# A change to a kernel

A Trainium2 kernel in raw Bass. Each change is traced through the code before it is run; then its result is given, and at the end why.

## The inputs

From the reference program:

~~~python
D_MODEL = 1024
BATCH = 1
SEQ = 256
DEPTH = 2
GRID_W = 64
CTX_LEN = 256
HEAD_DIM = 64
ROPE_THETA = 10000.0
NORM_EPS = 1e-6
NEG_INF = -1e30
SWA_HEADS = 8
SWA_KV_HEADS = 2
WINDOW = 128
BLOCK = 128
RWKV_HEADS = 8
RWKV_WIDTH = RWKV_HEADS * HEAD_DIM
DECAY_LORA = 64
AAA_LORA = 64
GATE_LORA = 128
RWKV_GN_EPS = 64e-5
DIFF_HEADS = 4
DIFF_V_DIM = 2 * HEAD_DIM
DIFF_SUBLN_EPS = 1e-5
N_BRANCHES = 3
D_FF = 2816
N_EXPERTS = 8
TOP_K = 2
D_FF_EXPERT = 3584
MOE_BLOCK = 128
N_DENSE = (DEPTH + 1) // 2
N_MOE = DEPTH // 2
SWA_Q = SWA_HEADS * HEAD_DIM
SWA_KV = SWA_KV_HEADS * HEAD_DIM
RWKV_SPLITS = (RWKV_WIDTH, RWKV_WIDTH, RWKV_WIDTH, DECAY_LORA, DECAY_LORA, AAA_LORA, AAA_LORA, GATE_LORA)
RWKV_COLS = 3 * RWKV_WIDTH + 2 * DECAY_LORA + 2 * AAA_LORA + GATE_LORA
DIFF_QK = DIFF_HEADS * 2 * HEAD_DIM
DIFF_V = DIFF_HEADS * DIFF_V_DIM
IN_SPLITS = (SWA_Q, SWA_KV, SWA_KV, RWKV_COLS, DIFF_QK, DIFF_QK, DIFF_V, N_BRANCHES * D_MODEL)
~~~

The reference program's inputs, by name, type and shape:

~~~text
x: float32 [1, 256, 1024]
c: float32 [1, 1024]
ctx: float32 [1, 256, 1024]
c_ctx: float32 [1024]
ada_w: float32 [2, 1024, 6144]
ada_b: float32 [2, 6144]
pre_mix_g: float32 [2, 1024]
post_mix_g: float32 [2, 1024]
pre_ffn_g: float32 [2, 1024]
post_ffn_g: float32 [2, 1024]
w_in: float32 [2, 1024, 7296]
swa_sink: float32 [2, 8]
rwkv_mu_prev: float32 [2, 1920]
rwkv_mu_next: float32 [2, 1920]
rwkv_w0: float32 [2, 2, 512]
rwkv_w_up: float32 [2, 2, 64, 512]
rwkv_a0: float32 [2, 2, 512]
rwkv_a_up: float32 [2, 2, 64, 512]
rwkv_g_up: float32 [2, 128, 512]
rwkv_k_k: float32 [2, 512]
rwkv_k_a: float32 [2, 512]
rwkv_r_k: float32 [2, 8, 64]
rwkv_lnx_g: float32 [2, 512]
rwkv_lnx_b: float32 [2, 512]
diff_lambda: float32 [2, 4, 64]
diff_subln_g: float32 [2, 128]
proj_swa: float32 [2, 512, 1024]
proj_rwkv: float32 [2, 512, 1024]
proj_diff: float32 [2, 512, 1024]
w_out: float32 [2, 1024, 1024]
ffn_w_gate: float32 [1, 1024, 2816]
ffn_w_up: float32 [1, 1024, 2816]
ffn_w_down: float32 [1, 2816, 1024]
router_w: float32 [1, 1024, 8]
moe_w_gate: float32 [1, 8, 1024, 3584]
moe_w_up: float32 [1, 8, 1024, 3584]
moe_w_down: float32 [1, 8, 3584, 1024]
~~~

## The kernel

This version passes the check below. Parts that the changes do not touch are left out, as marked.

~~~python
import math
from contextlib import ExitStack
import numpy as np
import concourse.bass as bass
from concourse import mybir
D = 1024
T = 512
SEQ = 256
KT = D // 128
HD = 64
CH = 64
NCH = T // CH
# ... lines 13 to 42 left out
        axis, half, i = q // 32, (q % 32) // 16, q % 16
# ... lines 44 to 82 left out
    def __init__(self, banks, full, free):
        self.banks, self.full, self.free = banks, full, free
        self.made = self.taken = self.due = 0
        self.jobs = {}
        self.starts = {}
# ... lines 88 to 90 left out
        self.taken = self.starts[name]
    def claim(self):
        self.due = max(0, self.made - len(self.banks) + 1)
        return self.banks[self.made % len(self.banks)]
    def done(self, name=None):
        self.made += 1
        self.jobs[name] = self.made
    def take(self):
        self.taken += 1
        return self.banks[(self.taken - 1) % len(self.banks)]
class Stream:
    def __init__(self, chunks, sems, slots):
        assert len(sems) == len(slots)
        self.chunks, self.sems, self.slots = chunks, sems, slots
        self.in_count = []
        total = [0] * len(sems)
        for n, parts in enumerate(chunks):
            total[n % len(sems)] += 16 * len(parts)
            self.in_count.append(total[n % len(sems)])
        self.arrived = 0
        self.released = []
    def landed(self):
        return self.sems[self.arrived % len(self.sems)], self.in_count[self.arrived]
    def arrive(self):
        self.arrived += 1
        return self.slots[(self.arrived - 1) % len(self.slots)]
# ... lines 117 to 129 stand in the diff
    def __call__(self, sem, k=1):
        self.n[sem.name] = self.n.get(sem.name, 0) + k
        return self.n[sem.name]
def trunk(nc, io, out):
# ... lines 134 to 139 left out
    with ctx:
        def sb(name, shape, dt=f32):
            return ctx.enter_context(nc.sbuf_tensor(name, shape, dt))
        def sem(name):
            return ctx.enter_context(nc.semaphore(name))
        HT = sb("HT", [128, KT, T])
        AT = sb("AT", [128, KT, T])
        SLOTS, SLOT = 3, 4096
        WR = sb("WR", [128, SLOTS, SLOT])
# ... lines 149 to 158 left out
        cvec = sb("cvec", [128, 32])
        sink8, cv2 = cvec[:, 8:16], cvec[:, 16:20]
        RS = sb("RS", [128, 2, T])
# ... lines 162 to 169 left out
        AR_W = 21064
        ar = sb("ar", [128, AR_W])
# ... lines 172 to 178 left out
        eye, perm, swap, blk, ones = tb("eye"), tb("perm"), tb("swap"), tb("blk"), tb("ones")
        masks = tb("masks").rearrange("p (m d c) -> p m d c", m=8, d=2)
        stacked = tb("stacked").rearrange("p (d c) -> p d c", d=2)
        def area(at, n, w=T):
            return ar[:, at:at + n * w].rearrange("p (n w) -> p n w", n=n)
# ... lines 184 to 188 left out
        HTf = HT[:, :, :].rearrange("p k t -> p (k t)")
        tail = [ar[:, TR0 + i * 512:TR0 + i * 512 + 512] for i in range(8)]
        Sst, bonus_tmp = tail[0], tail[7]
        kbb = tail[1].rearrange("p (n q w) -> p n q w", n=2, q=4)
        BK = [ar[:, TR0 + 1024:TR0 + 2048].rearrange("p (q w) -> p q w", q=8),
              RS[:, :, :].rearrange("p i t -> p (i t)").rearrange("p (q w) -> p q w", q=8)]
        E1, E2, E3 = tail[6], tail[4], tail[5]
        MV = HTf[:, 0:3072].rearrange("p (b n w) -> p b n w", b=2, n=3)
# ... lines 197 to 203 stand in the diff
        sgt = [HTf[:, 0:512], HTf[:, 512:1024]]
        onesw = HTf[:, 1024:1024 + CH]
        first_rows = [ar[:, 16384 + 512 * i:16896 + 512 * i] for i in range(2)]
        early_rows = [ar[:, 4096 + 512 * i:4608 + 512 * i] for i in range(2)]
        input_rows = HTf[:, 3584:4096]
        Qs, Qd = area(0, 4), area(2048, 4)
        Ks = area(4096, 2)
        Kd = area(5120, 4)
# ... lines 212 to 217 left out
        SQd = area(13824, 4)
# ... lines 219 to 224 left out
        MO = area(4096, KT)
        SQ = area(8192, KT)
        HM = {"mix": area(15872, KT), "ffn": area(0, KT)}
# ... lines 228 to 230 left out
        logit_cols = ar[:, 14592:14611]
        shift_rows = ar[:, 14624:14752]
# ... lines 233 to 239 stand in the diff
        WIDE = (512, 384)
        hidm = (area(8192, NB, WIDE[0]), area(9728, NB, WIDE[1]))
# ... lines 242 to 251 left out
        H = T // 2
        token_sums4 = ar[:, 0:4096].rearrange("p (i k t) -> p i k t", i=4, k=4)
        weight_sums4 = [y[:, :, :].rearrange("p i t -> p (i t)").rearrange("p (i k n) -> p i k n", i=4, k=4)
# ... lines 255 to 260 stand in the diff
        down_sums = [x[:, 0:11 * 128].rearrange("p (k n) -> p k n", k=11) for x in (YAf, YBf, ar[:, 4096:5504])]
# ... lines 262 to 268 left out
        banks = [ctx.enter_context(nc.psum_tensor(f"bank{i}", [128, 512], f32))[:, :] for i in range(8)]
        A = Ring(banks[0:3], sem("a_full"), sem("a_free"))
        V_ = Ring(banks[3:6], sem("v_full"), sem("v_free"))
        S = Ring(banks[6:8], sem("s_full"), sem("s_free"))
        SC = Ring([banks[0], banks[1], banks[2], banks[6]], sem("scores_full"), sem("scores_free"))
        PT = Ring(banks[5:6], sem("turned_full"), sem("turned_free"))
        PV = Ring([banks[4][:, 0:128]], sem("values_full"), sem("values_free"))
        GA = Ring(banks[7:8], sem("gate_full"), sem("gate_free"))
        PR = Ring(banks[3:4], sem("projection_full"), sem("projection_free"))
        AE = Ring(banks[6:7], sem("ahead_rows_full"), sem("ahead_rows_free"))
        TE = Ring(banks[7:8], sem("ahead_turned_full"), sem("ahead_turned_free"))
        A2 = Ring(banks[0:3], sem("a2_full"), sem("a2_free"))
        V2 = Ring(banks[3:6], sem("v2_full"), sem("v2_free"))
        S2 = Ring(banks[6:8], sem("s2_full"), sem("s2_free"))
        half_done = [sem("gate_half_products"), sem("up_half_products")]
        half_copied = [sem("gate_halves_copied"), sem("up_halves_copied")]
        half_added = [sem("gate_halves_added"), sem("up_halves_added")]
# ... lines 286 to 297 stand in the diff
                      lambda i, k: hidden_sums[i][k])
# ... lines 299 to 316 left out
        hm_ready = sem("residual_products_ready")
# ... lines 318 to 323 left out
        to_pe_a = sem("act_to_pe")
        to_pe_v = sem("vector_to_pe")
        to_act = sem("vector_to_act")
# ... lines 327 to 406 left out
        W = Stream(chunks, w_in, [WR[:, i, :] for i in range(SLOTS)])
        last = [WR[:, (len(chunks) - i) % SLOTS, :] for i in (3, 2, 1)]
# ... lines 409 to 412 left out
        landed, arrive, release = W.landed, W.arrive, W.release
# ... lines 414 to 432 left out
        marks = {}
# ... lines 434 to 437 left out
        def _(pe):
            seen = Seen()
            pe.wait_ge(vectors_in, 16)
            def mm(o, lhsT, rhs, first, last):
                return pe.matmul(o, lhsT, rhs, start=first, stop=last)
            def ada_product(l, j, A=A):
                first = l == 0 and j < 4
                if first:
                    pe.wait_ge(*E.landed())
                    w = E.arrive().rearrange("p (k n) -> p k n", k=KT)
                else:
                    pe.wait_ge(*landed())
                    w = arrive().rearrange("p (k n) -> p k n", k=KT)
                bank = A.claim()
                pe.wait_ge(A.free, A.due)
                for k in range(KT):
                    g = k % 4
                    last = mm(bank[32 * g:32 * g + 32, :], silc[:, k, :], w[:, k, :], k < 4, k >= 4)
                last.then_inc(A.full, 1)
                A.done(("ada", l, j))
                if not first:
                    release(A)
            def ada_turn(l, j, ring=S, A=A):
                pe.wait_ge(A.free, A.jobs[("ada", l, j)])
                bank = ring.claim()
                pe.wait_ge(ring.free, ring.due)
                for i in range(4):
                    last = mm(bank[:, 2 * i:2 * i + 2], ada_rows(l, j)[:, 128 * i:128 * i + 128], tb("sums")[:, 0:2], True, True)
                last.then_inc(ring.full, 1)
                ring.done(("turn", l, j))
# ... lines 468 to 544 left out
            def spread(name, c0, i=0):
                pe.wait_ge(diag_ready, seen(diag_ready))
                bank = S.claim()
# ... lines 548 to 553 stand in the diff
                    pe.wait_ge(ring.free, ring.due)
                    for k in range(KT):
                        if first and i == 0:
                            pe.wait_ge(at_ready, seen(at_ready))
                        last = mm(bank[:, c0:T], w[:, k, 128 * i:128 * i + 128], (AT if src is None else src)[:, k, c0:T], k == 0,
                                  k == KT - 1)
                    last.then_inc(ring.full, 1)
                    ring.done((tag, i))
                    if beside:
                        beside(i)
# ... lines 564 to 800 left out
            def beside_queries(l, i):
# ... lines 802 to 804 left out
                else:
# ... lines 806 to 812 stand in the diff
                last.then_inc(V_.full, 1)
                V_.done(("rope", l, n))
            def attention_inputs(l):
                c0 = C0s[l]
                w8 = lambda w, n: w[:, 0:KT * n].rearrange("p (k n) -> p k n", k=KT)
                pe.wait_ge(*landed())
# ... lines 819 to 834 left out
# ... lines 835 to 849 stand in the diff
# ... lines 850 to 853 left out
                pe.wait_ge(*landed())
                w = w8(arrive(), 512)
                for b in range(4):
# ... lines 857 to 862 left out
                    if b == 0:
                        rope(l, 8)
                        ada_turn(l, 8)
                    elif b < 3:
# ... lines 867 to 872 stand in the diff
# ... lines 873 to 888 left out
            def attention(l):
                its = items(l)
# ... lines 891 to 981 left out
                pe.wait_ge(SC.free, SC.made)
# ... lines 983 to 989 stand in the diff
                    merge_gate(l, 2, j, w, 4)
# ... lines 991 to 1001 stand in the diff
                pe.wait_ge(*landed())
                w = arrive().rearrange("p (k n) -> p k n", k=4)
                for j in range(KT):
                    merge_proj(l, 2, j, w[:, :, 128 * j:128 * j + 128])
# ... lines 1006 to 1012 stand in the diff
                    if n == 0 and l == 1:
                        shift_products()
                    if n == 1 and l == 1:
# ... lines 1016 to 1022 stand in the diff
                            at = landed()
                            pe.wait_ge(*at)
# ... lines 1025 to 1030 left out
                    pe.wait_ge(OUT.added, 12)
                for j in range(2 if l else 0):
                    pe.wait_ge(*landed())
# ... lines 1034 to 1040 left out
                ada_product(l, 11)
# ... lines 1042 to 1089 stand in the diff
                f1, f2 = slice(0, 128), slice(128, 256)
                old, new = slice(0, H), slice(H, T)
                sums = weight_sums4[q % 2]
                def product(out, lhs, rhs, opened=False):
                    for k in range(4):
                        last = pe.matmul(out, lhs(k), rhs(k), start=not opened and k == 0, stop=k == 3, skip_group_check=opened)
                    last.then_inc(half_done[g], 1)
                if c == 0:
                    ring = (A, V_)[g]
                    pe.wait_ge(ring.free, ring.made)
# ... lines 1100 to 1128 left out
            def ffn(l):
# ... lines 1130 to 1146 left out
                for j in range(1, FT // 2):
# ... lines 1148 to 1151 left out
                    if j == EARLY[0]:
                        pe.wait_ge(S.free, S.made)
# ... lines 1154 to 1161 left out
                pe.wait_ge(hid_ready, 3 * (FT // 2 - 1))
# ... lines 1163 to 1169 stand in the diff
                        at = landed()
                        if f == 0:
                            pe.wait_ge(*at)
# ... lines 1173 to 1283 left out
                def beside(e, name, s_, c):
                    if (name, s_) == ("gate", 0) and e and c in (1, 2):
                        combine(e - 1, c - 1)
                    if (name, s_, c) == ("up", 0, 0) and e < NE - 1:
                        gather(e + 1)
                    if (name, s_, c) == ("up", 0, 1):
                        weights_turned(e)
                    if (name, s_) == ("gate", 1) and c in (1, 2):
                        hidden_turned(e, 2 * c - 2)
                        hidden_turned(e, 2 * c - 1)
# ... lines 1294 to 1373 left out
        def _(act):
# ... lines 1375 to 1383 left out
            def f(out, in_, func, **k):
                return act.activation(out, in_, func, **k)
            def free(ins, name=None):
                ins.then_inc(A.free, 1)
                if name is not None:
                    marks[name] = A.taken
# ... lines 1390 to 1406 left out
            def shifts(c0, m, tiles=range(KT)):
                for k in tiles:
                    for s in range(c0 // SEQ, 2):
                        act.wait_ge(at_scaled, seen(at_scaled))
                        ins = f(AT[:, k, SEQ * s:SEQ * s + SEQ], AT[:, k, SEQ * s:SEQ * s + SEQ], ACT.Identity,
                                bias=mods[:, m + k, s:s + 1])
                    a(ins, at_ready)
            def ada():
# ... lines 1415 to 1417 left out
                act.wait_ge(S.free, S.jobs[("sums", "first")])
                token_root(root2, sums[:, :, 0])
# ... lines 1420 to 1425 stand in the diff
                act.wait_ge(V_.free, V_.jobs[("low", l, 0)])
# ... lines 1427 to 1494 left out
            def group_root(l, j):
# ... lines 1496 to 1498 left out
                if j:
                    act.wait_ge(to_act, seen(to_act))
                free(f(RS[:, 0, c0:T], bank[:, c0:T], ACT.Sqrt, bias=cvec[:, 1:2]), ("gnroot", l, j))
            def attention_inputs(l):
                c0 = C0s[l]
# ... lines 1504 to 1512 stand in the diff
# ... lines 1513 to 1515 left out
                    if n == 8:
                        act.wait_ge(to_act, seen(to_act))
# ... lines 1518 to 1524 left out
            def attention(l):
                its = items(l)
                c0 = C0s[l]
                for n in range(len(its) + 1):
                    if n < len(its):
                        kind, u, qb = its[n]
# ... lines 1531 to 1551 left out
                    if n < len(its):
                        for b, j in beside_units(l, n, KT - 1):
# ... lines 1554 to 1557 left out
                            f(sgb[:, j % 2, c0:T], bank[:, c0:T], ACT.Sigmoid).then_inc(GA.free, 1)
                            marks[("sgb", l, b, j)] = GA.taken
            def gate(l, b, j, out):
# ... lines 1561 to 1564 left out
            def merge(l):
                c0 = C0s[l]
                for j in range(4):
# ... lines 1568 to 1600 stand in the diff
                if which == "ffn":
                    halves_out(DOWN, AT, lambda k: down_squares[k % 2], down_part)
# ... lines 1603 to 1612 left out
            def ffn(l):
# ... lines 1614 to 1690 left out
        def _(dve):
# ... lines 1692 to 1694 left out
            def v(ins, s=None, wait=True):
                s = s or chain[0]
                own[s.name] = own.get(s.name, 0) + 1
                ins.then_inc(s, 1)
                if wait:
                    dve.wait_ge(s, own[s.name])
# ... lines 1701 to 1712 left out
            def ada_turned(l, j, ring=S):
                bank = ring.take()
                dve.wait_ge(ring.full, ring.taken)
                TT(mods[:, 4 * j:4 * j + 4, :], bank[:, 0:8].rearrange("p (i s) -> p i s", s=2),
                   V(l, "ada_b")[:, 4 * j:4 * j + 4].unsqueeze(2).to_broadcast([128, 4, 2]), ALU.add).then_inc(ring.free, 1)
# ... lines 1718 to 1779 left out
            def products(c0, which, old):
# ... lines 1781 to 1814 stand in the diff
# ... lines 1815 to 1936 left out
            def last_norm():
# ... lines 1938 to 1941 left out
                for k in range(KT):
# ... lines 1943 to 1948 stand in the diff
# ... lines 1949 to 2150 left out
            def recurrence_output(l):
                c0 = C0s[l]
                dve.wait_ge(V_.free, V_.taken)
# ... lines 2154 to 2159 stand in the diff
                    vf(TT(YA[:, j, c0:T], YA[:, j, c0:T], bank[:, c0:T], ALU.subtract))
# ... lines 2161 to 2164 left out
                for j in range(4):
                    y = YA[:, j, c0:T]
                    dve.wait_ge(A.free, marks[("gnroot", l, j)])
# ... lines 2168 to 2172 left out
            def attention_inputs(l):
# ... lines 2174 to 2178 left out
                def rope(n):
                    x = rope_tiles[n]
                    bank = V_.take()
                    dve.wait_ge(V_.full, V_.taken)
                    v(TT(rtmp[:, 0, 0:SEQ], bank[:, 0:SEQ], sn, ALU.mult))
# ... lines 2184 to 2195 stand in the diff
                    vf(dve.tensor_copy(Vt[:, b, 128:640], bank[:, :]), wait=False)
# ... lines 2197 to 2211 left out
            def attention(l):
# ... lines 2213 to 2250 left out
                def empty(n):
                    kind, u, qb = its[n]
# ... lines 2253 to 2255 left out
                    dve.tensor_copy((YA if kind == "s" else YC)[:, u, qc], bank).then_inc(PV.free, 1)
                for n in range(len(its) + 2):
                    if n == len(its) // 2:
                        dve.wait_ge(lam_out, seen(lam_out))
                        v(STT(cvec[:, 6:7], cvec[:, 4:5], LAM[l], cvec[:, 5:6], ALU.add, ALU.subtract))
                    if n < len(its):
                        maxima(n)
                    if 1 <= n <= len(its):
                        normalise(n - 1)
                    if n >= 2:
                        empty(n - 2)
                    if 1 <= n <= len(its):
                        for b, j in beside_units(l, n - 1, 11):
                            bank = PR.take()
                            dve.wait_ge(GA.free, marks[("sgb", l, b, j)])
                            dve.wait_ge(PR.full, PR.taken)
                            if b == 1:
                                TT(MG[:, j, c0:T], sgb[:, j % 2, c0:T], bank[:, c0:T], ALU.mult).then_inc(PR.free, 1)
                            else:
                                v(TT(mtmp[:, c0:T], sgb[:, j % 2, c0:T], bank[:, c0:T], ALU.mult))
                                TT(MG[:, j, c0:T], MG[:, j, c0:T], mtmp[:, c0:T], ALU.add).then_inc(PR.free, 1)
# ... lines 2277 to 2283 stand in the diff
                vf(TT(MG[:, j, c0:T], MG[:, j, c0:T], mtmp[:, c0:T], ALU.add))
            def merge(l):
                c0 = C0s[l]
                dve.wait_ge(PV.free, PV.taken)
# ... lines 2288 to 2298 stand in the diff
                    sum_weights(1)
                    output_weights(OUT, 0)
                for j in range(KT):
                    merged(l, 2, j, sgd8[:, j, :])
# ... lines 2303 to 2309 stand in the diff
                    v(TT(t[:, 1], MG[:, 4:8, H:T], t[:, 0], ALU.subtract), OUT.tokens_ready)
                    v(TT(t[:, 2], MG[:, 4:8, H:T], MG[:, 0:4, H:T], ALU.subtract), OUT.tokens_ready, wait=False)
                    v(TT(t[:, 3], MG[:, 4:8, 0:H], t[:, 1], ALU.subtract), OUT.tokens_ready, wait=False)
# ... lines 2313 to 2591 left out
~~~

## The check

Each version is built for the chip and then run in the instruction-level simulator with its race detector on. The run must end, and the outputs must be finite and agree with the reference within bounds. A version can fail by a data race, a semaphore race, a deadlock, NaN or inf, wrong values, a read of memory that it has not written, or a refusal by the build. The simulator fills memory that was never written with NaN and refuses most reads of bytes that still belong to an earlier tile.

## Change 1, to the kernel above

~~~diff
--- before.py
+++ after.py
@@ -117,13 +117,15 @@
     def release(self, ring):
         self.released.append((ring.full, ring.made))
 class Halved:
-    def __init__(self, sem, name, K, reuse, raw, weight_sum, half, token_sum):
-        self.K, self.reuse = K, reuse
+    def __init__(self, sem, name, K, reuse, copies, raw, weight_sum, half, token_sum, tokens_ready=None):
+        self.K, self.reuse, self.copies = K, reuse, copies
         self.raw, self.weight_sum, self.half, self.token_sum = raw, weight_sum, half, token_sum
         self.done, self.copied = sem(name + "_half_products"), sem(name + "_halves_copied")
-        self.added, self.squared = sem(name + "_halves_added"), sem(name + "_squares_ready")
-        self.weights_ready, self.tokens_ready = sem(name + "_weight_sums_ready"), sem(name + "_token_sums_ready")
+        self.added, self.ready = sem(name + "_halves_added"), sem(name + "_tiles_ready")
+        self.weights_ready = sem(name + "_weight_sums_ready")
+        self.tokens_ready = tokens_ready or sem(name + "_token_sums_ready")
         self.weights, self.banks = {}, {}
+        self.x_read = lambda p: (self.ready, 2 * p + 2)
 class Seen:
     def __init__(self):
         self.n = {}
@@ -197,7 +199,7 @@
         LTs = [HTf[:, 3072 + 512 * b:3584 + 512 * b] for b in range(2)]
         CC = ar[:, TR0 + 8 * 512:TR0 + 8 * 512 + 8 * CW].rearrange("p (q w) -> p q w", q=8)
         assert TR0 + 8 * 512 + 8 * CW <= AR_W
-        tmpO = tail[0:2]
+        tmpO = [HTf[:, 0:512], HTf[:, 512:1024]]
         thw, wdin, adin, gdin, sgd = tail[0:5]
         thw1, adin1 = HTf[:, 1536:2048], HTf[:, 2048:2560]
         kktmp = [HTf[:, 2560:3072], HTf[:, 3072:3584], tail[5], tail[6]]
@@ -233,7 +235,7 @@
         shift_logits = ar[:, 14752:14760]
         rwt = ar[:, 20992:20992 + KT * NE].rearrange("p (k e) -> p k e", k=KT)
         sgb = rtmp
-        sgd8 = area(15872, KT)
+        sgd8 = area(8192, KT)
         mtmp = ar[:, 19968:20480]
         hid = area(8192, FT)
         CAP, NB = 96, 3
@@ -255,6 +257,10 @@
                         for y in (YA, YB, YC)]
         part = [ar[:, 5120 + 768 * g:5888 + 768 * g] for g in range(2)]
         out_part = ar[:, 13824:14592]
+        input_sums4 = ar[:, 15872:19968].rearrange("p (i k t) -> p i k t", i=4, k=4)
+        qk_weight_sums = [ar[:, a:a + 2048].rearrange("p (i k n) -> p i k n", i=4, k=4) for a in (13824, 9728)]
+        qk_part = HTf[:, 1024:1792]
+        gate_part = ar[:, 12800:13568]
         down_part = ar[:, 5504:6272]
         YAf, YBf, YCf = [y[:, :, :].rearrange("p i t -> p (i t)") for y in (YA, YB, YC)]
         RSf = RS[:, :, :].rearrange("p i t -> p (i t)")
@@ -286,12 +292,24 @@
         gated = sem("gate_halves_activated")
         hid_ready = sem("hidden_halves_ready")
         weight_sums_ready, token_sums_ready = sem("weight_sums_ready"), sem("token_sums_ready")
-        OUT = Halved(sem, "mixer_output", 4, 2,
+        input_sums_ready = sem("input_token_sums_ready")
+        QK = Halved(sem, "query_key", 4, 2, 4,
+                    lambda p, f, h: QK.weights[p][0][2][:, 4 * h:4 * h + 4, 256 * (p % 2) + 128 * f:256 * (p % 2) + 128 * f + 128],
+                    lambda p, i: qk_weight_sums[p % 2][:, i, :, :],
+                    lambda h, s_, k: AT[:, 4 * h + k, H * s_:H * s_ + H],
+                    lambda i, k: input_sums4[:, i, k, :], input_sums_ready)
+        GATE = Halved(sem, "last_gate", 4, 2, 3,
+                      lambda p, f, h: GATE.weights[p][0][2][:, 4 * h:4 * h + 4, 256 * (p % 2) + 128 * f:256 * (p % 2) + 128 * f + 128],
+                      lambda p, i: weight_sums4[1 - p % 2][:, i, :, :],
+                      lambda h, s_, k: AT[:, 4 * h + k, H * s_:H * s_ + H],
+                      lambda i, k: input_sums4[:, i, k, :], input_sums_ready)
+        QK.x_read = lambda p: (QK.copied, 4 * p + 4)
+        OUT = Halved(sem, "mixer_output", 4, 2, 4,
                      lambda p, f, h: OUT.weights[p][0][2][:, 4 * h:4 * h + 4, 256 * (p % 2) + 128 * f:256 * (p % 2) + 128 * f + 128],
                      lambda p, i: weight_sums4[p % 2][:, i, :, :],
                      lambda h, s_, k: MG[:, 4 * h + k, H * s_:H * s_ + H],
                      lambda i, k: out_sums4[:, i, k, :])
-        DOWN = Halved(sem, "down", 11, 1,
+        DOWN = Halved(sem, "down", 11, 1, 4,
                       lambda p, f, h: DOWN.weights[p][f][2][:, :, h, :],
                       lambda p, i: down_sums[(0, 1, None, 2)[i]] if i != 2 else DOWN.weights[p][1][2][:, :, 0, :],
                       lambda h, s_, k: hid[:, 2 * k + h, H * s_:H * s_ + H],
@@ -548,6 +566,47 @@
                 pe.wait_ge(S.free, S.due)
                 mm(bank[:, c0:T], ones, diag[i][:, c0:T], True, True).then_inc(S.full, 1)
                 S.done(("spread", name, i))
+            def halved(h, p, first=None, beside=None):
+                x, y, z = [b[:, 0:H] for b in h.banks[p]]
+                def product(out, lhs, rhs, opened=False):
+                    for k in range(h.K):
+                        last = pe.matmul(out, lhs[:, k, :], rhs(k), start=not opened and k == 0, stop=k == h.K - 1,
+                                         skip_group_check=opened)
+                    last.then_inc(h.done, 1)
+                if p >= 2:
+                    pe.wait_ge(*h.x_read(p - 2))
+                product(x, h.raw(p, 0, 0), lambda k: h.half(0, 0, k))
+                if first:
+                    pe.wait_ge(*first)
+                if p:
+                    pe.wait_ge(h.added, 3 * p)
+                product(y, h.raw(p, 0, 1), lambda k: h.half(1, 0, k))
+                pe.wait_ge(h.weights_ready, 4 * p + 2)
+                if p == 0:
+                    pe.wait_ge(h.tokens_ready, 2 if h.K == 4 else 11)
+                pe.wait_ge(h.copied, h.copies * p + 1)
+                product(x, h.weight_sum(p, 1), lambda k: h.token_sum(1, k), True)
+                if beside:
+                    beside()
+                pe.wait_ge(h.added, 3 * p + 1)
+                product(z, h.weight_sum(p, 0), lambda k: h.token_sum(0, k))
+                pe.wait_ge(h.weights_ready, 4 * p + 4)
+                if p == 0:
+                    pe.wait_ge(h.tokens_ready, 3)
+                pe.wait_ge(h.copied, h.copies * p + 2)
+                product(x, h.weight_sum(p, 2), lambda k: h.token_sum(2, k), True)
+                pe.wait_ge(h.copied, h.copies * p + 3)
+                product(z, h.weight_sum(p, 3), lambda k: h.half(1, 1, k), True)
+                if p == 0:
+                    pe.wait_ge(h.tokens_ready, 4)
+                if len(h.weights[p]) > 1:
+                    pe.wait_ge(*h.weights[p][1][0:2])
+                pe.wait_ge(h.added, 3 * p + 2)
+                product(x, h.raw(p, 1, 1), lambda k: h.token_sum(3, k), True)
+            def halves_banks(h):
+                other = V_.banks[(V_.made + 1) % 3]
+                for p in range(4):
+                    h.banks[p] = (A.banks[0] if p % 2 == 0 else other, A.banks[1], A.banks[2])
             def feature_major(w, n_tiles, c0, ring, tag, src=None, first=False, beside=None):
                 for i in range(n_tiles):
                     bank = ring.claim()
@@ -806,7 +865,10 @@
                     group_statistic(l, "var", i - 1)
             def rope(l, n):
                 kind, at = (("qs", 0), ("ks", 4), ("qd", 5), ("kd", 9))[(n >= 4) + (n >= 5) + (n >= 9)]
-                pe.wait_ge(A.free, A.jobs[((kind, l), n - at)])
+                if l == 0 and n >= 5:
+                    pe.wait_ge(QK.added, 3 * ((n - 5) // 2) + 3 - (n - 5) % 2)
+                else:
+                    pe.wait_ge(A.free, A.jobs[((kind, l), n - at)])
                 bank = V_.claim()
                 pe.wait_ge(V_.free, V_.due)
                 last = mm(bank[:, 0:SEQ], perm, rope_tiles[n][:, SEQ:T], True, True)
@@ -835,15 +897,36 @@
                 release(V_)
                 ada_turn(l, 5)
                 ada_product(l, 6)
-                pe.wait_ge(*landed())
-                feature_major(w8(arrive(), 512), 4, c0, A, ("qd", l), beside=lambda i: rope(l, i))
-                release(A)
-                ada_turn(l, 6)
-                ada_product(l, 7)
-                pe.wait_ge(*landed())
-                feature_major(w8(arrive(), 512), 4, 0, A, ("kd", l), beside=lambda i: rope(l, 4 + i))
-                release(A)
-                ada_turn(l, 7)
+                if l == 0:
+                    x0, yz, x1 = [A.banks[(A.made + i) % 3] for i in range(3)]
+                    for p in range(4):
+                        QK.banks[p] = ((x0, x1, x1, x0)[p], yz, yz)
+                for n in range(2):
+                    pe.wait_ge(*landed())
+                    if l == 0:
+                        if n == 0:
+                            pe.wait_ge(A.free, A.made)
+                        at = landed()
+                        w = w8(arrive(), 512)
+                        for p in (2 * n, 2 * n + 1):
+                            QK.weights[p] = [at + (w,)]
+                            if p == 2:
+                                pe.wait_ge(*QK.x_read(1))
+                            if p == 3:
+                                pe.wait_ge(A.free, A.made)
+                            def turned():
+                                rope(l, 2 * p)
+                                rope(l, 2 * p + 1)
+                            halved(QK, p, None, turned)
+                        W.released.append((QK.done, 14 * n + 14))
+                    else:
+                        feature_major(w8(arrive(), 512), 4, (c0, 0)[n], A, (("qd", "kd")[n], l), beside=lambda i: rope(l, 4 * n + i))
+                        release(A)
+                    ada_turn(l, 6 + n)
+                    if n == 0:
+                        ada_product(l, 7)
+                if l == 0:
+                    pe.wait_ge(QK.added, 12)
                 bank = A.claim()
                 pe.wait_ge(A.free, A.due)
                 pe.wait_ge(V_.free, V_.jobs[("rope", l, 4)])
@@ -867,6 +950,8 @@
                         rope(l, 7 + 2 * b)
                         rope(l, 8 + 2 * b)
                 release(V_)
+                if l == 0:
+                    pe.wait_ge(*QK.x_read(3))
                 ada_product(l, 9)
                 ada_turn(l, 9)
             def merge_gate(l, b, j, w, tiles):
@@ -983,7 +1068,26 @@
                 pe.wait_ge(GA.free, GA.made)
             def merge(l):
                 c0 = C0s[l]
-                for j in range(KT):
+                def diff_squares(j):
+                    pe.wait_ge(to_pe_a, seen(to_pe_a))
+                    bank = AE.claim()
+                    pe.wait_ge(AE.free, AE.due)
+                    mm(bank[:, c0:T], ones, SQd[:, j, c0:T], True, True).then_inc(AE.full, 1)
+                    AE.done(("dfsum", l, j))
+                if l == 0:
+                    for p in range(4):
+                        GATE.banks[p] = (A.banks[p % 2], A.banks[2], A.banks[2])
+                        if p % 2 == 0:
+                            at = landed()
+                            pe.wait_ge(*at)
+                            w = arrive().rearrange("p (k n) -> p k n", k=KT)
+                        GATE.weights[p] = [at + (w,)]
+                        halved(GATE, p, None, (lambda: diff_squares(2 * p)) if p < 2 else None)
+                        if p < 2:
+                            diff_squares(2 * p + 1)
+                        if p % 2:
+                            W.released.append((GATE.done, 7 * p + 7))
+                for j in range(KT if l else 0):
                     if j % 4 == 0:
                         pe.wait_ge(*landed())
                         w = arrive().rearrange("p (k n) -> p k n", k=KT)
@@ -991,11 +1095,7 @@
                     if j % 4 == 3:
                         release(A)
                     if j < 4:
-                        pe.wait_ge(to_pe_a, seen(to_pe_a))
-                        bank = A.claim()
-                        pe.wait_ge(A.free, A.due)
-                        mm(bank[:, c0:T], ones, SQd[:, j, c0:T], True, True).then_inc(A.full, 1)
-                        A.done(("dfsum", l, j))
+                        diff_squares(j)
                 pe.wait_ge(to_pe_v, seen(to_pe_v))
                 pe.wait_ge(PV.free, PV.made)
                 pe.wait_ge(PR.free, PR.made)
@@ -1006,7 +1106,7 @@
                 release(V_)
                 if l:
                     pe.wait_ge(V_.free, V_.jobs[("merge", l, 2, KT - 1)])
-                squared = lambda k: ((OUT.squared, k + 1) if l == 0 else (A.free, A.jobs[(("wo", l, k // 4), k % 4)]))
+                squared = lambda k: ((OUT.ready, k + 1) if l == 0 else (A.free, A.jobs[(("wo", l, k // 4), k % 4)]))
                 def summed(n):
                     if n in (2, 4, 6):
                         pair_summed(("mix", l), c0, n - 2, lambda k: SQ[:, k, :], lambda k: HM["mix"][:, k, :], squared, l == 1)
@@ -1016,7 +1116,7 @@
                         shift_turned()
                 if l == 0:
                     halves_banks(OUT)
-                    pe.wait_ge(A.free, A.made)
+                    pe.wait_ge(GATE.ready, 8)
                     pe.wait_ge(V_.free, V_.jobs[("merge", l, 2, 3)])
                     for p in range(4):
                         if p % 2 == 0:
@@ -1042,48 +1142,6 @@
                 spread(("mix", l), c0, 0)
                 if l == 0:
                     spread(("mix", l), c0, 1)
-            def halved(h, p, first=None, beside=None):
-                x, y, z = [b[:, 0:H] for b in h.banks[p]]
-                def product(out, lhs, rhs, opened=False):
-                    for k in range(h.K):
-                        last = pe.matmul(out, lhs[:, k, :], rhs(k), start=not opened and k == 0, stop=k == h.K - 1,
-                                         skip_group_check=opened)
-                    last.then_inc(h.done, 1)
-                if p >= 2:
-                    pe.wait_ge(h.squared, 2 * p - 2)
-                product(x, h.raw(p, 0, 0), lambda k: h.half(0, 0, k))
-                if first:
-                    pe.wait_ge(*first)
-                if p:
-                    pe.wait_ge(h.added, 3 * p - 2)
-                product(y, h.raw(p, 0, 1), lambda k: h.half(1, 0, k))
-                pe.wait_ge(h.weights_ready, 4 * p + 2)
-                if p == 0:
-                    pe.wait_ge(h.tokens_ready, 2 if h.K == 4 else 11)
-                pe.wait_ge(h.copied, 4 * p + 1)
-                product(x, h.weight_sum(p, 1), lambda k: h.token_sum(1, k), True)
-                if beside:
-                    beside()
-                if p:
-                    pe.wait_ge(h.added, 3 * p)
-                product(z, h.weight_sum(p, 0), lambda k: h.token_sum(0, k))
-                pe.wait_ge(h.weights_ready, 4 * p + 4)
-                if p == 0:
-                    pe.wait_ge(h.tokens_ready, 3)
-                pe.wait_ge(h.copied, 4 * p + 2)
-                product(x, h.weight_sum(p, 2), lambda k: h.token_sum(2, k), True)
-                pe.wait_ge(h.copied, 4 * p + 3)
-                product(z, h.weight_sum(p, 3), lambda k: h.half(1, 1, k), True)
-                if p == 0:
-                    pe.wait_ge(h.tokens_ready, 4)
-                if len(h.weights[p]) > 1:
-                    pe.wait_ge(*h.weights[p][1][0:2])
-                pe.wait_ge(h.added, 3 * p + 2)
-                product(x, h.raw(p, 1, 1), lambda k: h.token_sum(3, k), True)
-            def halves_banks(h):
-                other = V_.banks[(V_.made + 1) % 3]
-                for p in range(4):
-                    h.banks[p] = (A.banks[0] if p % 2 == 0 else other, A.banks[1], A.banks[2])
             def halves_multiplied(l, j, g, w):
                 c, q = j - 1, 2 * j - 2 + g
                 x, y, z = [b[:, 0:H] for b in banks[3 * g:3 * g + 3]]
@@ -1163,7 +1221,7 @@
                 halves_banks(DOWN)
                 marks["last_down_chunk"] = W.arrived + 6
                 down_summed = lambda k0: pair_summed(("ffn", l), 0, k0, lambda k: down_squares[k % 2],
-                                                     lambda k: HM["ffn"][:, k, :], lambda k: (DOWN.squared, k + 1))
+                                                     lambda k: HM["ffn"][:, k, :], lambda k: (DOWN.ready, k + 1))
                 for p in range(4):
                     DOWN.weights[p] = []
                     for f in range(2):
@@ -1420,6 +1478,24 @@
                 for j in range(4):
                     ada_row(0, j)
                     shifts(0, 0, (2 * j, 2 * j + 1))
+            def halves_copied(h, p, part):
+                x, y, z = [b[:, 0:H] for b in h.banks[p]]
+                if p:
+                    act.wait_ge(h.added, 3 * p)
+                for n, bank, at in ((1, x, 0), (3, x, 1), (4, z, 2)):
+                    act.wait_ge(h.done, 7 * p + n)
+                    f(part[:, H * at:H * at + H], bank, ACT.Copy).then_inc(h.copied, 1)
+            def halves_out(h, MO, SQ, part):
+                for p in range(4):
+                    x = h.banks[p][0][:, 0:H]
+                    halves_copied(h, p, part)
+                    act.wait_ge(h.added, 3 * p + 2)
+                    f(SQ(2 * p + 1)[:, H:T], MO[:, 2 * p + 1, H:T], ACT.Square)
+                    act.wait_ge(h.added, 3 * p + 3)
+                    f(SQ(2 * p), MO[:, 2 * p, :], ACT.Square).then_inc(h.ready, 1)
+                    act.wait_ge(h.done, 7 * p + 7)
+                    f(MO[:, 2 * p + 1, 0:H], x, ACT.Copy).then_inc(h.copied, 1)
+                    f(SQ(2 * p + 1)[:, 0:H], x, ACT.Square).then_inc(h.ready, 1)
             def recurrence_inputs(l):
                 if l:
                     act.wait_ge(spilled, 16)
@@ -1504,9 +1580,16 @@
                 for n, (dst, c) in enumerate([(Qs[:, j, :], c0) for j in range(4)] + [(Ks[:, 0, :], 0)] +
                                              [(Qd[:, j, :], c0) for j in range(4)] +
                                              [(Kd[:, j, :], 0) for j in range(4)]):
-                    bank = A.take()
-                    act.wait_ge(A.full, A.taken)
-                    free(f(dst[:, c:T], bank[:, c:T], ACT.Copy))
+                    if l == 0 and n >= 5:
+                        if n % 2:
+                            halves_copied(QK, (n - 5) // 2, qk_part)
+                        else:
+                            act.wait_ge(QK.done, 7 * ((n - 5) // 2) + 7)
+                            f(dst[:, 0:H], QK.banks[(n - 5) // 2][0][:, 0:H], ACT.Copy).then_inc(QK.copied, 1)
+                    else:
+                        bank = A.take()
+                        act.wait_ge(A.full, A.taken)
+                        free(f(dst[:, c:T], bank[:, c:T], ACT.Copy))
                     if 1 <= n < 4:
                         group_root(l, n - 1)
                     if n in (3, 4, 8):
@@ -1568,33 +1651,29 @@
                     if j == 0:
                         act.wait_ge(to_act, seen(to_act))
                     a(f(SQd[:, j, c0:T], YC[:, j, c0:T], ACT.Square), to_pe_a)
-                for j in range(KT):
+                def diff_root(j):
+                    bank = AE.take()
+                    act.wait_ge(AE.full, AE.taken)
+                    if j:
+                        act.wait_ge(to_act, seen(to_act))
+                    f(RS[:, 0, c0:T], bank[:, c0:T], ACT.Sqrt, scale=1.0 / 128, bias=cvec[:, 2:3]).then_inc(AE.free, 1)
+                    marks[("dfroot", l, j)] = AE.taken
+                for p in range(0 if l else 4):
+                    x, out = GATE.banks[p][0][:, 0:H], sgd8[:, 2 * p:2 * p + 2, :]
+                    halves_copied(GATE, p, gate_part)
+                    act.wait_ge(GATE.added, 3 * p + 2)
+                    f(out[:, 1, H:T], out[:, 1, H:T], ACT.Sigmoid)
+                    act.wait_ge(GATE.added, 3 * p + 3)
+                    f(out[:, 0, :], out[:, 0, :], ACT.Sigmoid).then_inc(GATE.ready, 1)
+                    act.wait_ge(GATE.done, 7 * p + 7)
+                    f(out[:, 1, 0:H], x, ACT.Sigmoid).then_inc(GATE.ready, 1)
+                    diff_root(p)
+                for j in range(KT if l else 0):
                     gate(l, 2, j, sgd8[:, j, :])
                     if j < 4:
-                        bank = A.take()
-                        act.wait_ge(A.full, A.taken)
-                        if j:
-                            act.wait_ge(to_act, seen(to_act))
-                        free(f(RS[:, 0, c0:T], bank[:, c0:T], ACT.Sqrt, scale=1.0 / 128, bias=cvec[:, 2:3]),
-                             ("dfroot", l, j))
-                    if j == 4:
-                        act.wait_ge(to_act, seen(to_act))
+                        diff_root(j)
+                act.wait_ge(to_act, seen(to_act))
                 copies(l, c0, SQ, "mix")
-            def halves_out(h, MO, SQ, part):
-                for p in range(4):
-                    x, y, z = [b[:, 0:H] for b in h.banks[p]]
-                    if p:
-                        act.wait_ge(h.added, 3 * p)
-                    for n, bank, at in ((1, x, 0), (3, x, 1), (4, z, 2)):
-                        act.wait_ge(h.done, 7 * p + n)
-                        f(part[:, H * at:H * at + H], bank, ACT.Copy).then_inc(h.copied, 1)
-                    act.wait_ge(h.added, 3 * p + 2)
-                    f(SQ(2 * p + 1)[:, H:T], MO[:, 2 * p + 1, H:T], ACT.Square)
-                    act.wait_ge(h.added, 3 * p + 3)
-                    f(SQ(2 * p), MO[:, 2 * p, :], ACT.Square).then_inc(h.squared, 1)
-                    act.wait_ge(h.done, 7 * p + 7)
-                    f(MO[:, 2 * p + 1, 0:H], x, ACT.Copy).then_inc(h.copied, 1)
-                    f(SQ(2 * p + 1)[:, 0:H], x, ACT.Square).then_inc(h.squared, 1)
             def copies(l, c0, sq, which):
                 if (which, l) == ("mix", 0):
                     halves_out(OUT, MO, lambda k: SQ[:, k, :], out_part)
@@ -1781,34 +1860,6 @@
                 for k in range(KT):
                     dve.wait_ge(mo_copied, seen(mo_copied))
                     v(TT(HM[which][:, k, c0:T], old[:, k, c0:T], MO[:, k, c0:T], ALU.mult), hm_ready, wait=False)
-            def output_weights(h, p):
-                for at in h.weights[p]:
-                    dve.wait_ge(*at[0:2])
-                if p >= h.reuse:
-                    dve.wait_ge(h.done, 7 * (p - h.reuse) + 6)
-                r, o = h.raw, h.weight_sum
-                v(TT(o(p, 0), r(p, 1, 1), r(p, 1, 0), ALU.add), h.weights_ready)
-                v(TT(o(p, 1), o(p, 0), r(p, 0, 0), ALU.subtract), h.weights_ready)
-                v(TT(o(p, 3), r(p, 0, 1), o(p, 1), ALU.subtract), h.weights_ready, wait=False)
-                v(TT(o(p, 2), r(p, 0, 0), r(p, 1, 0), ALU.subtract), h.weights_ready, wait=False)
-            def halves_joined(h, p, which, old, MO, part):
-                x, y, z = [b[:, 0:H] for b in h.banks[p]]
-                p1, p12, p2 = [part[:, H * i:H * i + H] for i in range(3)]
-                f1, f2, a, b = 2 * p, 2 * p + 1, slice(0, H), slice(H, T)
-                dve.wait_ge(h.copied, 4 * p + 1)
-                dve.wait_ge(h.done, 7 * p + 2)
-                v(TT(MO[:, f1, a], y, p1, ALU.add), h.added, wait=False)
-                dve.wait_ge(h.copied, 4 * p + 3)
-                dve.wait_ge(h.done, 7 * p + 5)
-                v(TT(MO[:, f2, b], x, p2, ALU.add), h.added, wait=False)
-                dve.wait_ge(h.done, 7 * p + 6)
-                v(TT(MO[:, f1, b], z, p12, ALU.add), h.added)
-                v(TT(HM[which][:, f1, :], old[:, f1, :], MO[:, f1, :], ALU.mult), hm_ready, wait=False)
-                v(TT(HM[which][:, f2, b], old[:, f2, b], MO[:, f2, b], ALU.mult), wait=False)
-                if p + h.reuse < 4:
-                    output_weights(h, p + h.reuse)
-                dve.wait_ge(h.copied, 4 * p + 4)
-                v(TT(HM[which][:, f2, a], old[:, f2, a], MO[:, f2, a], ALU.mult), hm_ready, wait=False)
             def both_norms(c0, ci, cn, old, MO=MO):
                 token_sums(c0)
                 b = slice(c0 // 128, 4)
@@ -1943,6 +1994,39 @@
                     x = FA[:, k, :]
                     v(STT(x, x, coef[:, 3, k, 1:2], bank[:, c], ALU.mult, ALU.mult))
                     v(TT(HT[:, k, c], HT[:, k, c], x, ALU.add), h_ready, wait=False)
+            def output_weights(h, p):
+                for at in h.weights[p]:
+                    dve.wait_ge(*at[0:2])
+                if p >= h.reuse:
+                    dve.wait_ge(h.done, 7 * (p - h.reuse) + 6)
+                r, o = h.raw, h.weight_sum
+                v(TT(o(p, 0), r(p, 1, 1), r(p, 1, 0), ALU.add), h.weights_ready)
+                v(TT(o(p, 1), o(p, 0), r(p, 0, 0), ALU.subtract), h.weights_ready)
+                v(TT(o(p, 3), r(p, 0, 1), o(p, 1), ALU.subtract), h.weights_ready, wait=False)
+                v(TT(o(p, 2), r(p, 0, 0), r(p, 1, 0), ALU.subtract), h.weights_ready, wait=False)
+            def halves_added(h, p, f1, f2, part, middle=None):
+                x, y, z = [b[:, 0:H] for b in h.banks[p]]
+                p1, p12, p2 = [part[:, H * i:H * i + H] for i in range(3)]
+                a, b = slice(0, H), slice(H, T)
+                dve.wait_ge(h.copied, h.copies * p + 1)
+                dve.wait_ge(h.done, 7 * p + 2)
+                v(TT(f1[:, a], y, p1, ALU.add), h.added, wait=False)
+                if middle:
+                    middle()
+                dve.wait_ge(h.copied, h.copies * p + 3)
+                dve.wait_ge(h.done, 7 * p + 5)
+                v(TT(f2[:, b], x, p2, ALU.add), h.added, wait=False)
+                dve.wait_ge(h.done, 7 * p + 6)
+                v(TT(f1[:, b], z, p12, ALU.add), h.added)
+            def halves_joined(h, p, which, old, MO, part):
+                f1, f2, a, b = 2 * p, 2 * p + 1, slice(0, H), slice(H, T)
+                halves_added(h, p, MO[:, f1, :], MO[:, f2, :], part)
+                v(TT(HM[which][:, f1, :], old[:, f1, :], MO[:, f1, :], ALU.mult), hm_ready, wait=False)
+                v(TT(HM[which][:, f2, b], old[:, f2, b], MO[:, f2, b], ALU.mult), wait=False)
+                if p + h.reuse < 4:
+                    output_weights(h, p + h.reuse)
+                dve.wait_ge(h.copied, 4 * p + 4)
+                v(TT(HM[which][:, f2, a], old[:, f2, a], MO[:, f2, a], ALU.mult), hm_ready, wait=False)
             def shifted(l, n):
                 bank = V_.take()
                 dve.wait_ge(V_.full, V_.taken)
@@ -2154,6 +2238,12 @@
                 dve.wait_ge(S.free, S.taken)
                 for j in range(4):
                     v(dve.memset(cvec[:, 3:4], 0.0), to_pe_v)
+                if l == 0:
+                    t = input_sums4
+                    v(TT(t[:, 0], AT[:, 0:4, H:T], AT[:, 0:4, 0:H], ALU.subtract), input_sums_ready)
+                    v(TT(t[:, 1], AT[:, 4:8, H:T], t[:, 0], ALU.subtract), input_sums_ready)
+                    v(TT(t[:, 2], AT[:, 4:8, H:T], AT[:, 0:4, H:T], ALU.subtract), input_sums_ready, wait=False)
+                    v(TT(t[:, 3], AT[:, 4:8, 0:H], t[:, 1], ALU.subtract), input_sums_ready, wait=False)
                 for j in range(4):
                     bank = V_.take()
                     dve.wait_ge(V_.full, V_.taken)
@@ -2184,12 +2274,24 @@
                     v(TT(x[:, SEQ:T], x[:, SEQ:T], cs, ALU.mult))
                     vf(TT(x[:, SEQ:T], x[:, SEQ:T], rtmp[:, 0, 0:SEQ], ALU.add))
                 ada_turned(l, 5)
-                for n in range(4):
-                    rope(n)
-                ada_turned(l, 6)
-                for n in range(4, 8):
-                    rope(n)
-                ada_turned(l, 7)
+                if l == 0:
+                    output_weights(QK, 0)
+                    output_weights(QK, 1)
+                for n in range(2):
+                    if l == 0:
+                        tile = (Qd, Kd)[n]
+                        for p in (2 * n, 2 * n + 1):
+                            def turned():
+                                rope(2 * p)
+                                rope(2 * p + 1)
+                            i = 2 * (p % 2)
+                            halves_added(QK, p, tile[:, i, :], tile[:, i + 1, :], qk_part, turned)
+                            if p < 2:
+                                output_weights(QK, p + 2)
+                    else:
+                        for i in range(4):
+                            rope(4 * n + i)
+                    ada_turned(l, 6 + n)
                 for b in range(4):
                     bank = V_.take()
                     dve.wait_ge(V_.full, V_.taken)
@@ -2277,7 +2379,10 @@
                                 dve.wait_ge(PR.free, PR.taken)
             def merged(l, b, j, g):
                 c0 = C0s[l]
-                dve.wait_ge(A.free, marks[("sgb", l, b, j)])
+                if l:
+                    dve.wait_ge(A.free, marks[("sgb", l, b, j)])
+                else:
+                    dve.wait_ge(GATE.ready, j + 1)
                 bank = V_.take()
                 dve.wait_ge(V_.full, V_.taken)
                 v(TT(mtmp[:, c0:T], g[:, c0:T], bank[:, c0:T], ALU.mult))
@@ -2288,11 +2393,22 @@
                 dve.wait_ge(PR.free, PR.taken)
                 v(dve.memset(cvec[:, 3:4], 0.0), to_act)
                 v(dve.memset(cvec[:, 3:4], 0.0), to_pool)
-                for j in range(4):
-                    dve.wait_ge(A.free, marks[("dfroot", l, j)])
+                def diff_scaled(j):
+                    dve.wait_ge(AE.free, marks[("dfroot", l, j)])
                     v(dve.reciprocal(RS[:, 1, c0:T], RS[:, 0, c0:T]), to_act)
                     ins = STT(YC[:, j, c0:T], YC[:, j, c0:T], cvec[:, 7:8], RS[:, 1, c0:T], ALU.mult, ALU.mult)
                     v(ins, dve_step if j < 3 else to_pe_v)
+                if l == 0:
+                    output_weights(GATE, 0)
+                    output_weights(GATE, 1)
+                    for p in range(4):
+                        halves_added(GATE, p, sgd8[:, 2 * p, :], sgd8[:, 2 * p + 1, :], gate_part)
+                        if p < 2:
+                            output_weights(GATE, p + 2)
+                        diff_scaled(p)
+                else:
+                    for j in range(4):
+                        diff_scaled(j)
                 if l == 1:
                     logit_weights()
                 if l == 0:
@@ -2303,7 +2419,6 @@
                     if l == 0 and j == 1:
                         output_weights(OUT, 1)
                     if l == 0 and j == 3:
-                        dve.wait_ge(A.full, A.jobs[("gate", l, 2, KT - 1)])
                         v(TT(out_sums4[:, 0], MG[:, 0:4, H:T], MG[:, 0:4, 0:H], ALU.subtract), OUT.tokens_ready)
                 if l == 0:
                     t = out_sums4
~~~

### Trace

1. The diff, in order.
   - `Halved` gains `copies`, `ready` for `squared`, an optional shared `tokens_ready`, and `x_read`.
   - `tmpO` moves to HTf 0:1024 and `sgd8` to arena 8192:12288.
   - New views are `input_sums4` (15872:19968), `qk_weight_sums` (13824:15872, 9728:11776), `qk_part` (HTf 1024:1792) and `gate_part` (12800:13568).
   - New objects are QK and GATE. OUT and DOWN pass 4 copies.
   - PE `halved` moves and its `added` waits change. `rope` waits on `QK.added` for n >= 5 in layer 0.
   - PE `attention_inputs` runs QK in four pairs. PE `merge` runs GATE in four pairs, and `diff_squares` moves from ring A to ring AE (bank 6).
   - ACT gets `halves_copied`, QK copies, GATE sigmoids and `diff_root`.
   - DVE gets the input sums, `halves_added`, QK and GATE joining, and `diff_scaled` on AE. A `dve.wait_ge(A.full, ...)` goes.

2. Protocol inside one pair of `halved`. Products count `done` from 7p+1 to 7p+7. ACT copies x at 7p+1, x at 7p+3 and z at 7p+4. PE opens product 3 at `copied` +1, product 5 at +2 and product 6 at +3. DVE adds y (`added` 3p+1), x (3p+2) and z (3p+3). PE waits 3p+1 before z, and 3p+2 before product 7. DVE's first add needs `copied` +1 and `done` 7p+2, both earlier on PE. No cycle arises inside a pair.

3. Can y and z share a bank, as QK and GATE have them? y of pair p overwrites z of p-1, which DVE read at `added` 3p; the line `pe.wait_ge(h.added, 3 * p)` covers it. z of p overwrites y of p, read at 3p+1; the new unconditional `pe.wait_ge(h.added, 3 * p + 1)` covers that.

4. QK counts and banks. Copies per pair are three in `halves_copied` plus one at even n, so 4p+4 is right. The x banks are x0, x1, x1, x0. `ada_product(l, 7)` claims x0 after pair 1. Is pair 0's x read by then? Pair 1 waited `copied` >= 5, which includes pair 0's fourth copy. Pair 2 on x1 adds `QK.x_read(1)`, `copied` 8. Pair 3 on x0 waits `A.free, A.made`, covering the ada row. These banks are covered.

5. `rope` thresholds. n=5 needs Qd tile 0, columns SEQ:T: 3*0+3-0 = 3, the z add. n=6 needs tile 1, H:T: 2, the x add. n=8 gives 3+3-1 = 5, and n=9 gives 6+3 = 9. All match. Ropes 4 and 5 run beside pair 2, when `added` is already at least 7 on DVE's path. DVE runs the same two ropes as `middle`, just after `added` 3p+1. PE issues them before waiting 3p+1, and neither blocks the other.

6. Do the QK chunks arrive? The order is ada 6, qd, ada 7, kd over three slots, so kd takes ada 6's slot, which ring A released. DVE's `output_weights(QK, 2)` after pair 0 therefore does not hang on the release of qd.

7. GATE weight sums use YB for pairs 0 and 2, and YA for 1 and 3. `output_weights(OUT, 0)` then writes YA. DVE waited `GATE.done` 27 in pair 3, and product 28 reads `raw`, so YA is finished with. `sgd8` overlaps SQ at 8192. In layer 0 SQ is written after `OUT.added`, which DVE reaches after all `merged` calls; in layer 1 PE waits for the last merge job first. That overlap is ordered.

8. GATE with its side work, layer 0, PE order. Let M be `AE.made` on entry. AE has one bank, so `claim` sets `due = max(0, made - 1 + 1) = made`.
   - Pair 0: products 1 to 3, then the beside call `diff_squares(0)`, with wait `AE.free >= M`. Products 4 to 7 follow.
   - After pair 0: `if p < 2: diff_squares(2 * p + 1)` issues `diff_squares(1)`, waiting `AE.free >= M+1`.
   - Pair 1: products 8, 9 and 10, then beside `diff_squares(2)`, waiting `AE.free >= M+2`.

9. Who brings AE.free to those values? Only `diff_root` in this phase: `f(RS[:, 0, c0:T], ...).then_inc(AE.free, 1)`. On ACT, pair p runs `halves_copied`, the sigmoids, `act.wait_ge(GATE.done, 7 * p + 7)`, the last sigmoid, then `diff_root(p)`.
   - Pair 0: ACT waits `done` 7. PE reaches 7 before it waits for M+1, so `diff_root(0)` runs and `diff_squares(1)` proceeds.
   - Pair 1: M+2 requires `diff_root(1)`. It stands behind `GATE.done >= 14` on ACT, whose queue is strict FIFO.

10. Could `done` reach 14 while PE waits in `diff_squares(2)`? At that call PE has issued products 8, 9 and 10, so `GATE.done` is at most 10. Products 11 to 14 follow the wait in PE's stream; the Trainium skill page on TensorE states that matmuls start and complete in program order, with only weight loads pulled ahead. They cannot pass. ACT gets through its copies for counts 8 and 10, then waits `done` 11 for z. PE waits `AE.free` M+2, held behind that. The cycle is closed.

11. Might another party break it? DVE in pair 1 adds y at `done` 9, then waits `copied` for z's partial, and never increments `AE.free`. The `to_pe_a` wait is fed by the four SQd squares before ACT's GATE loop, so it is not what stops PE. Earlier AE uses are already counted in M, and later ones sit behind this point. Swapping which `diff_squares` is called does not apply: the lambda is evaluated at once with p = 1, giving 2.

12. Remaining places. The removed `A.full` wait is replaced by `GATE.done` 27 for AT's last read in product 6. AE's bank 6 before ring S is covered by the last `diff_scaled` on `to_pe_v`. Other tenants of HTf 1024:1792 and of arena 15872:19968 during attention are in left-out lines.

13. Weighing. The unseen tenants stay only possible faults. The PE and ACT cycle in GATE pair 1 is certain on every schedule: PE at `AE.free >= M+2` with `GATE.done` 10, ACT at `GATE.done >= 11`. The run is expected to stop in layer 0's merge.

Verdict before the run: it deadlocks (chance of passing: 3 in 100).

### Result

The version deadlocked.

~~~text
DeadlockException: Deadlock detected!
simulate(): machine quiescent with 30 timeline(s) still parked — deadlock:
  core 0 I-28834: parked on SemWait { wait: SyncWait { sync_type: semaphore, id: 142, ant_name: Some("last_gate_half_products"), wait_mode: sem_ge_imm, wait_value: Some(11), wait_reg: None }, receive_overhead_ns: 8 }
  core 0 I-32437: parked on SemWait { wait: SyncWait { sync_type: semaphore, id: 143, ant_name: Some("last_gate_halves_copied"), wait_mode: sem_ge_imm, wait_value: Some(6), wait_reg: None }, receive_overhead_ns: 11 }
  core 0 I-36369: parked on SemWait { wait: SyncWait { sync_type: semaphore, id: 178, ant_name: Some("h_ready"), wait_mode: sem_ge_imm, wait_value: Some(16), wait_reg: None }, receive_overhead_ns: 8 }
  core 0 I-36446: parked on SemWait { wait: SyncWait { sync_type: semaphore, id: 142, ant_name: Some("last_gate_half_products"), wait_mode: sem_ge_imm, wait_value: Some(14), wait_reg: None }, receive_overhead_ns: 0 }
  core 0 I-5112: parked on SemWait { wait: SyncWait { sync_type: semaphore, id: 117, ant_name: Some("ahead_rows_free"), wait_mode: sem_ge_imm, wait_value: Some(2), wait_reg: None }, receive_overhead_ns: 29 }
[cut]
~~~

## Trying a fix

Steps 8 to 10 found this. With M = 0, PE waits `ahead_rows_free` 2, ACT waits `last_gate_half_products` 11 and DVE `last_gate_halves_copied` 6. PE must issue each `diff_squares(p)` inside pair p, requiring only `diff_root(p - 1)`. The message is cut.

~~~diff
--- before.py
+++ after.py
@@ -1083,7 +1083,5 @@
                             w = arrive().rearrange("p (k n) -> p k n", k=KT)
                         GATE.weights[p] = [at + (w,)]
-                        halved(GATE, p, None, (lambda: diff_squares(2 * p)) if p < 2 else None)
-                        if p < 2:
-                            diff_squares(2 * p + 1)
+                        halved(GATE, p, None, lambda: diff_squares(p))
                         if p % 2:
                             W.released.append((GATE.done, 7 * p + 7))
~~~

In pair p the side call waits `AE.free` at p, reached by `diff_root(p - 1)`, which needs `GATE.done` 7p; those products are already issued. Four calls still match four roots, and `to_act` and `to_pe_a` keep their counts. `diff_squares(3)` precedes the `to_pe_v` wait. The risk is a hidden race from the new arena tenants, or a layer 1 fault, in code that the first run never reached. The known cycle is certainly gone, which outweighs that. Chance of passing: 80 in 100.

The patched version passed the check.

The pass confirms that the cycle is gone and that the new arena tenants give no fault in the simulator; the patched version was not run on a chip. The patch cures the fault and puts one side job in each of the four pairs. No printed line shows another place to mend. "PE must issue each `diff_squares(p)` inside pair p" is too strong: `diff_squares(1)` already worked between pairs 0 and 1, and `diff_squares(2)` could stand directly after pair 1.

## Why change 1 failed

The deciding rule comes from the code's waits and in-order streams: a claim on a ring must not wait for a free increment that stands behind products issued after the claim. With one bank, as in AE, each claim waits for the free increments of all earlier jobs. Before the change PE and ACT each took gate tile j and then its side job, so no wait crossed that order. The Trainium skill's hang page names unsatisfiable semaphore waits as a cause of hangs, so a chip would hang too (not run).

The trace in hindsight. The forecast of a deadlock was right. Steps 8 to 10 decided it, and step 11 rightly ruled out DVE as a rescuer.

The message also prints a wait for `last_gate_half_products` 14. It is likely not ACT's, which is held at 11, but the weight stream's wait on the release `(GATE.done, 7 * p + 7)` for p = 1. The printed 2 implies that step 8's M was 0, which the trace left open.

Step 12's other tenants of HTf 1024:1792 and arena 15872:19968 rested on left-out lines. The patched version keeps those addresses and passes, so they are sound in the simulator.

To carry over. When a side job that waits on a ring is placed inside another multi-product protocol, write down both engines' orders and check that the free increment it waits for does not stand behind a product issued after that wait.
